# A change to a kernel

A Trainium2 kernel in Tile for eight cores. Each change is traced through the code before it is run; then its result is given, and at the end why.

## The inputs

From the reference program:

~~~python
D_MODEL = 1024
BATCH = 1
SEQ = 512
DEPTH = 2
N_A_LAYERS = DEPTH // 2
N_B_LAYERS = DEPTH - N_A_LAYERS
SSM_EXPAND = 2
SSM_D_INNER = SSM_EXPAND * D_MODEL
SSM_HEAD_DIM = 64
SSM_HEADS = SSM_D_INNER // SSM_HEAD_DIM
SSM_GROUPS = 4
SSM_HEADS_PER_GROUP = SSM_HEADS // SSM_GROUPS
SSM_STATE = 128
SSM_CONV = 4
SSM_CHUNK = 128
SSM_CONV_DIM = SSM_D_INNER + 2 * SSM_GROUPS * SSM_STATE
SSM_IN_DIM = 2 * SSM_D_INNER + 2 * SSM_GROUPS * SSM_STATE + SSM_HEADS
SB_HEADS = 16
SB_HEAD_DIM = 64
SB_WIDTH = SB_HEADS * SB_HEAD_DIM
SB_BLOCK = 128
D_FF = 2816
FFN_CONV = 3
PLE_DIM = 256
NORM_EPS = 1e-6
SSM_NORM_EPS = 1e-5
kernel_name = "yoco_mamba2_stickbreak_hybrid"
~~~

The reference program's inputs, by name, type and shape, before any split over the cores:

~~~text
x: bfloat16 [1, 512, 1024]
p: bfloat16 [2, 1, 512, 256]
attn_norm: bfloat16 [2, 1024]
ffn_norm: bfloat16 [2, 1024]
ple_norm: bfloat16 [2, 1024]
ssm_in_proj: bfloat16 [1, 1024, 5152]
ssm_conv_w: bfloat16 [1, 4, 3072]
ssm_conv_b: bfloat16 [1, 3072]
ssm_dt_bias: bfloat16 [1, 32]
ssm_a_log: bfloat16 [1, 32]
ssm_d: bfloat16 [1, 32]
ssm_norm: bfloat16 [1, 2048]
ssm_out_proj: bfloat16 [1, 2048, 1024]
kv_norm: bfloat16 [1024]
w_kv: bfloat16 [1024, 2048]
w_q: bfloat16 [1, 1024, 1024]
w_o: bfloat16 [1, 1024, 1024]
ffn_up: bfloat16 [2, 1024, 5632]
ffn_conv_w: bfloat16 [2, 3, 5632]
ffn_conv_b: bfloat16 [2, 5632]
ffn_down: bfloat16 [2, 2816, 1024]
ple_gate: bfloat16 [2, 1024, 1024]
ple_proj: bfloat16 [2, 256, 1024]
final_norm: bfloat16 [1024]
~~~

## The kernel

This version passes the check below.

~~~python
import numpy as np
import ml_dtypes
import concourse.bass as bass
from concourse import mybir
ALL8 = ("core_a", "core_b", "hbm")
G = [list(range(8))]
BF = mybir.dt.bfloat16
FH = mybir.dt.float16
F32 = mybir.dt.float32
A = mybir.ActivationFunctionType
OP = mybir.AluOpType
NCH = 2
TT = 4 // NCH
T = 128 * TT
N = 16 * TT
FW = 1026
def input_shard_spec():
    return {
        "ssm_dt_bias": (None, ALL8),
        "ssm_a_log": (None, ALL8),
        "ssm_d": (None, ALL8),
        "ssm_norm": (None, ALL8),
        "ssm_out_proj": (None, ALL8, None),
        "w_q": (None, None, ALL8),
        "w_o": (None, ALL8, None),
        "ffn_down": (None, ALL8, None),
    }
def _consts():
    i = np.arange(128)
    p, f = i[:, None], i[None, :]
    cols = {
        "ident": (p == f),
        "tri_le": (p <= f),
        "tri_gt": (p > f),
        "mask": np.where(p <= f, -1e30, 0.0),
        "pair": (p % 16 == f % 16) & (p // 32 == f // 32),
        "sel": (p % 16 == np.arange(16)[None, :]),
    }
    off, parts, o = {}, [], 0
    for k, v in cols.items():
        v = np.asarray(v, dtype=np.float32)
        off[k] = (o, v.shape[1])
        o += v.shape[1]
        parts.append(v)
    return off, np.concatenate(parts, axis=1).astype(ml_dtypes.bfloat16)
def kernel(tc, ins, outs):
    nc = tc.nc
    off, table = _consts()
    ctab = nc.inline_tensor(table, name="consts")
    pidv = nc.sync.partition_id()
    pid = nc.sync.snap(pidv)
    grp = nc.sync.snap(pidv // 2)
    out = outs[0]
    with tc.sbuf_pool(name="w", bufs=1) as W, tc.sbuf_pool(name="s", bufs=2) as S, tc.psum_pool(name="ps", bufs=8) as PS:
        def ps(shape, dt=F32):
            return PS.tile(shape, dt, name="ps", tag="ps")
        def wt(name, shape, dt=BF, tag=None):
            return W.tile(shape, dt, name=name, tag=tag or name)
        ld = nc.sync.dma_start
        qa = nc.scalar.dma_start
        qp = nc.gpsimd.dma_start
        xt = wt("xt", [128, 4, 1024])
        cst = wt("cst", [128, table.shape[1]])
        for t in range(4):
            qa(out=xt[:, t, :], in_=ins["x"][0, t * 128:(t + 1) * 128, :])
            if t == 1:
                qa(out=cst[:], in_=ctab[:, :])
        uni = wt("uni", [128, 2, 128])
        nc.gpsimd.memset(uni[:, 0], 1.0)
        nc.gpsimd.memset(uni[:, 1], 1.0 / 1024)
        def C(k):
            if k in ("ones", "mean"):
                return uni[:, 0 if k == "ones" else 1]
            o, w = off[k]
            return cst[:, o:o + w]
        prm = wt("prm", [66, 128])
        for nm, r in (("attn_norm", 0), ("ffn_norm", 16), ("ple_norm", 32)):
            qa(out=prm[r:r + 16, :], in_=ins[nm].rearrange("l (k p) -> (l k) p", p=128))
        for nm, r in (("kv_norm", 48), ("final_norm", 56)):
            qa(out=prm[r:r + 8, :], in_=ins[nm].rearrange("(k p) -> k p", p=128))
        qa(out=prm[64:66, :], in_=ins["ssm_norm"][0].rearrange("(i p) -> i p", p=128))
        hv = wt("hv", [128, 16])
        qp(out=hv[:, 0:4], in_=ins["ssm_dt_bias"][0:1, :].to_broadcast([128, 4]))
        qp(out=hv[:, 4:8], in_=ins["ssm_a_log"][0:1, :].to_broadcast([128, 4]))
        dsk = ins["ssm_d"][0].rearrange("(i h) -> h i", h=2)
        for h in range(2):
            qp(out=hv[h * 64:(h + 1) * 64, 8:10], in_=dsk[h:h + 1, :].to_broadcast([64, 2]))
        w_in = wt("w_in", [128, 8, 768])
        w_dt = wt("w_dt", [128, 8, 4])
        ipj = ins["ssm_in_proj"][0].rearrange("(k p) c -> p k c", p=128)
        ld(out=w_dt[:], in_=ipj[:, :, bass.ds(pid * 4 + 5120, 4)])
        ld(out=w_in[:, :, 256:384], in_=ipj[:, :, bass.ds(grp * 128 + 4096, 128)])
        ld(out=w_in[:, :, 384:512], in_=ipj[:, :, bass.ds(grp * 128 + 4608, 128)])
        ld(out=w_in[:, :, 0:256], in_=ipj[:, :, bass.ds(pid * 256 + 2048, 256)])
        cwr = wt("cwr", [5, 512])
        for r0, r1, src in ((0, 4, ins["ssm_conv_w"][0]), (4, 5, ins["ssm_conv_b"])):
            ld(out=cwr[r0:r1, 0:256], in_=src[:, bass.ds(pid * 256, 256)])
            ld(out=cwr[r0:r1, 256:512].rearrange("k (b n) -> k b n", b=2),
               in_=src[:, 2048:3072].rearrange("k (b m) -> k b m", b=2)[:, :, bass.ds(grp * 128, 128)])
        ld(out=w_in[:, :, 512:768], in_=ipj[:, :, bass.ds(pid * 256, 256)])
        w_out = wt("w_out", [128, 2, 1024])
        ld(out=w_out[:], in_=ins["ssm_out_proj"][0].rearrange("(i p) c -> p i c", p=128))
        xo, po = [], []
        for c in range(NCH):
            x_ = wt(f"xo{c}", [N, 1024], tag=f"xo{c}")
            ld(out=x_[:], in_=ins["x"][0, c * T:(c + 1) * T, :].rearrange("(t m) f -> t m f", m=128)[:, bass.ds(pid * 16, 16), :])
            xo.append(x_)
        fw = wt("fw", [8, 2, 352])
        ld(out=fw[0:6], in_=ins["ffn_conv_w"].rearrange("l k (g c) -> (l k) g c", g=2)[:, :, bass.ds(pid * 352, 352)])
        ld(out=fw[6:8], in_=ins["ffn_conv_b"].rearrange("l (g c) -> l g c", g=2)[:, :, bass.ds(pid * 352, 352)])
        w_up, w_dn, w_pg, w_pp = [], [], [], []
        def load_ffn(l):
            u = wt(f"w_up{l}", [128, 8, 704], tag=("w_up0", "w_in")[l])
            src = ins["ffn_up"][l].rearrange("(k p) c -> p k c", p=128)
            for k in range(0, 8, 4):
                for g in range(2):
                    ld(out=u[:, k:k + 4, g * 352:(g + 1) * 352], in_=src[:, k:k + 4, bass.ds(pid * 352 + g * 2816, 352)])
            w_up.append(u)
            d = wt(f"w_dn{l}", [128, 3, 1024], tag=("w_dn0", "w_qkv")[l])
            for j in range(3):
                n = 128 if j < 2 else 96
                ld(out=d[0:n, j, :], in_=ins["ffn_down"][l, j * 128:j * 128 + n, :])
            w_dn.append(d)
            g = wt(f"w_pg{l}", [128, 8, 1024], tag="w_pg")
            src = ins["ple_gate"][l].rearrange("(k p) c -> p k c", p=128)
            for k in range(0, 8, 2):
                ld(out=g[:, k:k + 2, :], in_=src[:, k:k + 2, :])
            w_pg.append(g)
            pp = wt(f"w_pp{l}", [128, 2, 1024])
            ld(out=pp[:], in_=ins["ple_proj"][l].rearrange("(k p) c -> p k c", p=128))
            w_pp.append(pp)
        load_ffn(0)
        for c in range(NCH):
            p_ = wt(f"po{c}", [N, 2, 256])
            for l in range(2):
                ld(out=p_[:, l, :], in_=ins["p"][l, 0, c * T:(c + 1) * T, :].rearrange("(t m) f -> t m f", m=128)[:, bass.ds(pid * 16, 16), :])
            po.append(p_)
        w_qkv = wt("w_qkv", [128, 8, 384])
        kvs = ins["w_kv"].rearrange("(k p) c -> p k c", p=128)
        ld(out=w_qkv[:, :, 0:128], in_=ins["w_q"][0].rearrange("(k p) c -> p k c", p=128))
        ld(out=w_qkv[:, :, 128:256], in_=kvs[:, :, bass.ds(pid * 128, 128)])
        ld(out=w_qkv[:, :, 256:384], in_=kvs[:, :, bass.ds(pid * 128 + 1024, 128)])
        wqh = wt("wqh", [128, 8, 384], FH, tag="xt")
        w_o = wt("w_o", [128, 1024])
        ld(out=w_o[:], in_=ins["w_o"][0])
        load_ffn(1)
        idh = wt("idh", [128, 128], FH)
        nc.gpsimd.tensor_copy(idh[:], C("ident"))
        prmT = wt("prmT", [128, 66], F32)
        pg64 = wt("pg64", [128, 24], F32)
        cwT = wt("cwT", [128, 4, 5], F32)
        hvf = wt("hvf", [128, 16], F32)
        aneg = wt("aneg", [128, 4], F32)
        fwT = wt("fwT", [128, 2, 3, 8], F32)
        dgc = wt("dgc", [128, 4, 4, 128], tag="dg1")
        dgD = wt("dgD", [128, 2, 128])
        w_outh = wt("w_outh", [128, 2, 1024], FH)
        dgf = []
        def params_a():
            pt = ps([128, 66], BF)
            nc.tensor.transpose(pt[:], prm[:], C("ident")[0:66, 0:66])
            nc.vector.tensor_copy(prmT[:], pt[:])
        def params_h():
            nc.vector.tensor_copy(hvf[:, 0:10], hv[:, 0:10])
            nc.scalar.activation(aneg[:], hvf[:, 4:8], A.Exp)
            nc.vector.tensor_scalar(aneg[:], aneg[:], -1.0, None, OP.mult)
        def params_b():
            pt = ps([128, 4, 5])
            for j in range(4):
                nc.tensor.matmul(pt[:, j, :], cwr[:, j * 128:(j + 1) * 128], C("ident")[0:5, 0:5], start=True, stop=True)
            nc.vector.tensor_copy(cwT[:], pt[:])
            for j in (2, 3, 0, 1):
                nc.gpsimd.tensor_tensor(dgc[:, j], C("ident").unsqueeze(1).to_broadcast([128, 4, 128]), cwT[:, j, 0:4].unsqueeze(2).to_broadcast([128, 4, 128]), OP.mult)
            nc.gpsimd.tensor_tensor(dgD[:], C("ident").unsqueeze(1).to_broadcast([128, 2, 128]), hvf[:, 8:10].unsqueeze(2).to_broadcast([128, 2, 128]), OP.mult)
            nc.gpsimd.tensor_scalar(pg64[:, 0:16], prmT[:, 32:48], 1.0 / 64, None, OP.mult)
            nc.gpsimd.tensor_scalar(pg64[:, 16:24], prmT[:, 56:64], 1.0 / 64, None, OP.mult)
        def out_params():
            for i in range(2):
                nc.gpsimd.tensor_scalar(w_outh[:, i, :], w_out[:, i, :], prmT[:, 64 + i:65 + i], None, OP.mult)
        def ffn_params():
            pt = ps([128, 2, 3, 8])
            for gv in range(2):
                for j in range(3):
                    n = 128 if j < 2 else 96
                    nc.tensor.matmul(pt[0:n, gv, j, :], fw[:, gv, j * 128:j * 128 + n], C("ident")[0:8, 0:8], start=True, stop=True)
            for p0, p1, j0, j1 in ((0, 128, 0, 2), (0, 96, 2, 3)):
                nc.vector.tensor_copy(fwT[p0:p1, :, j0:j1], pt[p0:p1, :, j0:j1])
        def ffn_diag(l):
            d = wt(f"dgf{l}", [128, 6, 3, 128], tag=f"dg{l}")
            for gv in range(2):
                for j in range(3):
                    n = 128 if j < 2 else 96
                    nc.gpsimd.tensor_tensor(d[0:n, gv * 3 + j], C("ident")[0:n].unsqueeze(1).to_broadcast([n, 3, 128]),
                                            fwT[0:n, gv, j, l * 3:l * 3 + 3].unsqueeze(2).to_broadcast([n, 3, 128]), OP.mult)
            dgf.append(d)
        def qkv_params():
            for k in range(8):
                nc.gpsimd.tensor_scalar(wqh[:, k, 0:128], w_qkv[:, k, 0:128], prmT[:, 8 + k:9 + k], 0.125, OP.mult, OP.mult)
                nc.gpsimd.tensor_scalar(wqh[:, k, 128:384], w_qkv[:, k, 128:384], prmT[:, 48 + k:49 + k], None, OP.mult)
        def gain(r):
            return prmT[:, r:r + 8]
        I32 = mybir.dt.int32
        def rsqrt(x, shape, out_=None):
            g = S.tile(shape, F32, name="rq_g")
            e = S.tile(shape, F32, name="rq_e")
            y = out_ if out_ is not None else S.tile(shape, F32, name="rq_y")
            nc.vector.tensor_scalar(g[:].bitcast(I32), x[:].bitcast(I32), -0.5, 1594952294.0, OP.mult, OP.add)
            nc.vector.tensor_tensor(e[:], g[:], g[:], OP.mult)
            nc.vector.tensor_tensor(e[:], e[:], x[:], OP.mult)
            nc.vector.scalar_tensor_tensor(e[:], in0=e[:], scalar=-2.25332035, in1=e[:], op0=OP.add, op1=OP.mult)
            nc.vector.scalar_tensor_tensor(y[:], in0=e[:], scalar=2.28252904, in1=g[:], op0=OP.add, op1=OP.mult)
            return y
        marks = {}
        def st(lat, need=(), **eng):
            return lat, need, eng
        def run(flows):
            free = {}
            live = []
            for f in flows:
                try:
                    live.append([f, 0.0, next(f)])
                except StopIteration:
                    pass
            while live:
                best = None
                for i, (f, ready, (lat, need, eng)) in enumerate(live):
                    if any(n not in marks for n in need):
                        continue
                    t0 = max([ready] + [marks[n] for n in need] + [free.get(e, 0.0) for e in eng])
                    if best is None or t0 < best[0] - 1e-9:
                        best = (t0, i)
                assert best is not None, [x[2] for x in live]
                t0, i = best
                f, _, (lat, need, eng) = live[i]
                for e, b in eng.items():
                    free[e] = t0 + b
                run.now = t0 + max([lat] + list(eng.values()))
                live[i][1] = run.now
                try:
                    live[i][2] = next(f)
                except StopIteration:
                    live.pop(i)
        def mark(k):
            marks[k] = run.now
        hx = [wt(f"hx{c}", [128, 8, T], FH, tag=f"agr_k{c}") for c in range(NCH)]
        def stage0(c):
            yield st(1.1, act=1.1 * (TT + 1) // 2, dve=1.1 * TT // 2)
            ss = S.tile([128, TT], F32, name="ss")
            for t in range(TT):
                xs = xt[:, c * TT + t, :]
                junk = W.tile([128, 1024], BF, name="junk", tag=f"dec{2 + t % 2}")
                if (c * TT + t) % 2 == 0:
                    nc.scalar.activation(junk[:], xs, A.Square, accum_out=ss[:, t:t + 1])
                else:
                    nc.vector.scalar_tensor_tensor(junk[:], in0=xs, scalar=1.0, in1=xs, op0=OP.mult, op1=OP.mult, accum_out=ss[:, t:t + 1])
            if c == 0:
                params_a()
            yield st(1.4 + 0.2 * TT, dve=1.0)
            nc.vector.tensor_scalar(ss[:], ss[:], 1.0 / 1024, 1e-6, OP.mult, OP.add)
            rs = rsqrt(ss, [128, TT])
            dg = S.tile([128, TT, 128], FH, name="dgx", tag="cd")
            for t in range(TT):
                nc.vector.tensor_scalar(dg[:, t, :], C("ident"), rs[:, t:t + 1], None, OP.mult)
            for t in range(TT):
                yield st(1.2, pe=0.6, act=0.7, dve=0.6)
                for hf in range(2):
                    pt = ps([128, 4, 128])
                    for k in range(4):
                        nc.tensor.matmul(pt[:, k, :], xt[:, c * TT + t, (hf * 4 + k) * 128:(hf * 4 + k + 1) * 128], dg[:, t, :], start=True, stop=True)
                    if hf == 0:
                        nc.vector.tensor_tensor(hx[c][:, 0:4, t * 128:(t + 1) * 128], pt[:], gain(0)[:, 0:4].unsqueeze(2).to_broadcast([128, 4, 128]), OP.mult)
                    else:
                        for k in range(4):
                            nc.scalar.mul(hx[c][:, 4 + k, t * 128:(t + 1) * 128], pt[:, k, :], gain(4)[:, k:k + 1])
        ux = [wt(f"ux{c}", [128, 4, 3 + T], FH, tag=f"uf{c}") for c in range(NCH)]
        xsl = [wt(f"xsl{c}", [128, 4, T], FH, tag=f"agr_f{c}") for c in range(NCH)]
        zs = [wt(f"zs{c}", [128, 2, T], FH, tag=f"rcv_d{c}") for c in range(NCH)]
        dtt = [wt(f"dtt{c}", [128, TT, 4], F32) for c in range(NCH)]
        ahl = [wt(f"ahl{c}", [128, 2, TT, 4]) for c in range(NCH)]
        eD, eA = {}, {}
        def decay(c):
            yield st(0.5, pe=0.3, dve=0.3)
            if c == 0:
                params_h()
            pd = ps([128, TT, 4])
            for t in range(TT):
                for k in range(8):
                    nc.tensor.matmul(pd[:, t, :], hx[c][:, k, t * 128:(t + 1) * 128], w_dt[:, k, :], start=(k == 0), stop=(k == 7))
            sh = [128, TT, 4]
            v, e, q, y, r = (S.tile(sh, F32, name=f"sp_{n}") for n in "veqyr")
            nc.vector.tensor_tensor(v[:], pd[:], hvf[:, 0:4].unsqueeze(1).to_broadcast(sh), OP.add)
            nc.vector.scalar_tensor_tensor(e[:], in0=v[:], scalar=-1.0, in1=v[:], op0=OP.mult, op1=OP.min)
            nc.scalar.activation(e[:], e[:], A.Exp)
            yield st(2.2, dve=1.2)
            nc.vector.tensor_scalar(q[:], e[:], -0.07330983, 0.25271385, OP.mult, OP.add)
            nc.vector.tensor_tensor(q[:], q[:], e[:], OP.mult)
            nc.vector.scalar_tensor_tensor(q[:], in0=q[:], scalar=-0.48601312, in1=e[:], op0=OP.add, op1=OP.mult)
            nc.vector.scalar_tensor_tensor(y[:], in0=q[:], scalar=0.99958982, in1=e[:], op0=OP.add, op1=OP.mult)
            nc.scalar.activation(r[:], y[:], A.Exp, scale=-1.0)
            nc.vector.scalar_tensor_tensor(r[:], in0=e[:], scalar=1.0, in1=r[:], op0=OP.add, op1=OP.mult)
            nc.vector.scalar_tensor_tensor(y[:], in0=y[:], scalar=-1.0, in1=r[:], op0=OP.add, op1=OP.add)
            nc.vector.scalar_tensor_tensor(dtt[c][:], in0=v[:], scalar=0.0, in1=y[:], op0=OP.max, op1=OP.add)
            ad = S.tile(sh, F32, name="ad")
            nc.vector.tensor_tensor(ad[:], dtt[c][:], aneg[:].unsqueeze(1).to_broadcast(sh), OP.mult)
            nc.vector.tensor_copy(ahl[c][:, 0], ad[:])
            nc.vector.tensor_tensor(ahl[c][:, 1], ad[:], ahl[c][:, 0], OP.subtract)
            for t in range(TT):
                yield st(0.8, dve=0.7)
                rhs = S.tile([128, 2, 4, 128], BF, name="rhs")
                for i in range(2):
                    nc.vector.tensor_tensor(rhs[:, i], C("tri_le").unsqueeze(1).to_broadcast([128, 4, 128]),
                                            ahl[c][:, i, t, :].unsqueeze(2).to_broadcast([128, 4, 128]), OP.mult)
                yield st(1.6, pe=1.0, act=1.0)
                both = wt(f"dec{c * TT + t}", [128, 2, 4, 128], FH)
                for nm, dd, mat, d in (("eD", eD, "tri_gt", both[:, 0]), ("eA", eA, "ones", both[:, 1])):
                    if nm == "eA" and c == 0 and t == 0:
                        continue
                    p = ps([128, 4, 128])
                    for i in range(2):
                        nc.tensor.matmul(p[:], C(mat), rhs[:, i], start=(i == 0), stop=(i == 1))
                    nc.scalar.activation(d, p[:], A.Exp)
                    dd[c, t] = d
            mark(f"dec{c}")
        PM = 0.53 * T / 1000
        def in_proj(c):
            alldec = [f"dec{i}" for i in range(NCH)]
            for j in (2, 3, 0, 1):
                yield st(8 * PM + 0.4, pe=8 * PM, dve=0.3, need=[f"hx{c}"] + ([f"ux{c - 1}"] if c else []))
                u = ux[c][:, j, :]
                if c == 0:
                    nc.gpsimd.memset(u[:, 0:3], 0.0)
                else:
                    nc.scalar.copy(u[:, 0:3], ux[c - 1][:, j, T:T + 3])
                p = ps([128, T])
                for k in range(8):
                    nc.tensor.matmul(p[:], w_in[:, k, j * 128:(j + 1) * 128], hx[c][:, k, :], start=(k == 0), stop=(k == 7))
                nc.vector.tensor_copy(u[:, 3:], p[:])
            mark(f"ux{c}")
            for j in (2, 3, 0, 1):
                yield st(0.5, pe=4 * PM, act=0.3, need=alldec + ["cw"])
                p = ps([128, T])
                for k in range(4):
                    nc.tensor.matmul(p[:], dgc[:, j, k, :], ux[c][:, j, k:k + T], start=(k == 0), stop=(k == 3))
                nc.scalar.activation(xsl[c][:, j, :], p[:], A.Silu, bias=cwT[:, j, 4:5])
            for j in range(2):
                yield st(8 * PM + 0.4, pe=8 * PM, act=0.3)
                p = ps([128, T])
                for k in range(8):
                    nc.tensor.matmul(p[:], w_in[:, k, 512 + j * 128:512 + (j + 1) * 128], hx[c][:, k, :], start=(k == 0), stop=(k == 7))
                nc.scalar.activation(zs[c][:, j, :], p[:], A.Silu)
        state = wt("state", [128, 4, 64], F32)
        stateb = wt("stateb", [128, 4, 64], FH)
        snd1 = [wt(f"snd1{c}", [128, TT, FW], FH, tag=f"snd{c}") for c in range(NCH)]
        rcv1 = [wt(f"rcv1{c}", [128, TT, FW], FH, tag=f"rcv_o{c}") for c in range(NCH)]
        def ssd(c, t):
            first, last = (c == 0 and t == 0), (c == NCH - 1 and t == TT - 1)
            it = c * TT + t
            sl = slice(t * 128, (t + 1) * 128)
            Bt, Ct = xsl[c][:, 2, sl], xsl[c][:, 3, sl]
            yield st(1.3, pe=0.3, dve=0.9, act=0.2, pool=1.1)
            if not first:
                cd = S.tile([128, 4, 128], FH, name="cd")
                nc.vector.tensor_tensor(cd[:], eA[c, t], Ct.unsqueeze(1).to_broadcast([128, 4, 128]), OP.mult)
            pC = ps([128, 128])
            nc.tensor.matmul(pC[:], Bt, Ct, start=True, stop=True)
            pt = ps([128, 384], FH)
            for j in (0, 1, 2):
                nc.tensor.transpose(pt[:, j * 128:(j + 1) * 128], xsl[c][:, j, sl], idh[:])
            cbm = S.tile([128, 128], FH, name="cbm")
            nc.vector.tensor_tensor(cbm[:], pC[:], C("tri_le"), OP.mult)
            xr = S.tile([128, 4, 64], FH, name="xr")
            nc.vector.tensor_tensor(xr[:], pt[:, 0:256].rearrange("p (h d) -> p h d", h=4), dtt[c][:, t, :].unsqueeze(2).to_broadcast([128, 4, 64]), OP.mult)
            M = S.tile([128, 4, 128], FH, name="M")
            nc.vector.tensor_tensor(M[:], eD[c, t], cbm[:].unsqueeze(1).to_broadcast([128, 4, 128]), OP.mult)
            if not last:
                bt = S.tile([128, 128], FH, name="bt", tag="xr2")
                nc.scalar.copy(bt[:], pt[:, 256:384])
                yield st(0.9, pe=0.15, dve=0.8, act=0.2, need=[f"ssd{it - 1}"] if it else [])
                xrd = S.tile([128, 4, 64], FH, name="xrd", tag="hn")
                nc.vector.tensor_tensor(xrd[:], xr[:], eD[c, t][:, :, 127:128].to_broadcast([128, 4, 64]), OP.mult)
                pS = ps([128, 4, 64])
                nc.tensor.matmul(pS[:], bt[:], xrd[:], start=True, stop=True)
            yield st(0.6, pe=0.6, dve=0.4, need=[f"ssd{it - 1}"] if it else [])
            py = ps([128, 2, 128])
            for i in range(2):
                nc.tensor.matmul(py[:, i, :], dgD[:, i, :], xsl[c][:, i, sl], start=True, stop=False)
                for h in (2 * i, 2 * i + 1):
                    o = py[(h % 2) * 64:(h % 2) * 64 + 64, i, :]
                    nc.tensor.matmul(o, xr[:, h, :], M[:, h, :], start=False, stop=first)
                    if not first:
                        nc.tensor.matmul(o, stateb[:, h, :], cd[:, h, :], start=False, stop=True)
            g = S.tile([128, 2, 128], FH, name="g")
            nc.vector.tensor_tensor(g[:], py[:], zs[c][:, :, sl], OP.mult)
            if not last:
                if first:
                    nc.vector.tensor_copy(state[:], pS[:])
                else:
                    nc.vector.tensor_tensor(state[:], state[:], eA[c, t][:, :, 127:128].to_broadcast([128, 4, 64]), OP.mult)
                    nc.vector.tensor_tensor(state[:], state[:], pS[:], OP.add)
                nc.vector.tensor_copy(stateb[:], state[:])
            mark(f"ssd{it}")
            yield st(1.5, pe=1.1, dve=1.0, act=0.8)
            g2 = S.tile([128, 2, 128], BF, name="g2")
            nc.scalar.activation(g2[:], g[:], A.Square)
            for hf in range(2):
                p = ps([128, 512])
                for i in range(2):
                    nc.tensor.matmul(p[:], g[:, i, :], w_outh[:, i, hf * 512:(hf + 1) * 512], start=(i == 0), stop=(i == 1))
                if hf == 0:
                    nc.scalar.copy(snd1[c][:, t, 0:512], p[:])
                else:
                    nc.vector.tensor_copy(snd1[c][:, t, 512:1024], p[:])
            pq = ps([128, 2])
            for i in range(2):
                nc.tensor.matmul(pq[:, 0:1], g2[:, i, :], C("ones")[:, 0:1], start=(i == 0), stop=(i == 1))
            s2 = snd1[c][:, t, 1024:1026].bitcast(BF)
            nc.vector.tensor_copy(s2[:, 0:1], pq[:, 0:1])
            nc.vector.tensor_tensor(s2[:, 1:2], pq[:, 0:1], s2[:, 0:1], OP.subtract)
        XT = 2.6 + 0.003 * T
        def a2a(c, snd, rcv):
            with tc.collective(replica_groups=G, shared_outs=[rcv[:]], sems=1, stream=f"c{c}") as cc:
                inc = cc.remote_dma_broadcast_einops(rcv[:].rearrange("p t f -> p (t f)"), snd[:].rearrange("p t f -> p (t f)"),
                                                     remote_sem=cc.sems[0], rearrange="R (S a) f -> S (R a) f")
                cc.wait_inc(cc.sems[0], inc, acquire=[rcv[:]])
        def gather(c, snd, rcv):
            with tc.collective(replica_groups=G, shared_outs=[rcv], sems=1, stream=f"c{c}") as cc:
                inc = cc.remote_dma_broadcast_einops(rcv, snd, remote_sem=cc.sems[0], repeat="R p f -> S p R f")
                cc.wait_inc(cc.sems[0], inc, acquire=[rcv])
        h = [wt(f"h{c}", [128, 8, N], F32) for c in range(NCH)]
        def fold(c, rcv, sel, residual):
            hp = ps([128, 8, N])
            for k in range(8):
                if residual == "x":
                    nc.tensor.matmul(hp[:, k, :], xo[c][:, k * 128:(k + 1) * 128], C("ident")[0:N, 0:N], start=True, stop=False)
                for t in range(TT):
                    nc.tensor.matmul(hp[:, k, t * 16:(t + 1) * 16], rcv[:, t, k * 128:(k + 1) * 128], sel[:, t, :] if sel is not None else C("sel"),
                                     start=(residual != "x"), stop=(residual != "x" or t == TT - 1))
            if residual == "x":
                nc.vector.tensor_copy(h[c][:], hp[:])
            else:
                nc.vector.tensor_tensor(h[c][:], h[c][:], hp[:], OP.add)
        def fold1(c):
            yield st(2.2, pe=0.1, dve=1.3)
            pr = ps([128, TT])
            for i in range(2):
                nc.tensor.matmul(pr[:], C("pair"), rcv1[c][:, :, 1024 + i:1025 + i].bitcast(BF)[:, :, 0], start=(i == 0), stop=(i == 1))
            rs = S.tile([128, TT], F32, name="rs1")
            nc.vector.tensor_scalar(rs[:], pr[:], 1.0 / 512, 1e-5, OP.mult, OP.add)
            rs = rsqrt(rs, [128, TT])
            sel = S.tile([128, TT, 16], FH, name="selr")
            for t in range(TT):
                nc.vector.tensor_scalar(sel[:, t, :], C("sel"), rs[:, t:t + 1], None, OP.mult)
            yield st(1.0, pe=0.4, dve=0.3)
            fold(c, rcv1[c], sel, "x")
        def sumsq(c):
            sq = S.tile([128, 8, N], BF, name="sq")
            nc.scalar.activation(sq[:], h[c][:], A.Square)
            return sq
        def rowscale(c, sq, scale=1.0):
            pr = ps([128, N])
            for k in range(8):
                nc.tensor.matmul(pr[:], C("mean"), sq[:, k, :], start=(k == 0), stop=(k == 7))
            rs = S.tile([128, N], F32, name="rs")
            nc.vector.tensor_scalar(rs[:], pr[:], scale ** -2, 1e-6 * scale ** -2, OP.mult, OP.add)
            return rsqrt(rs, [128, N])
        agb = {}
        def norm_gather(c, nm, grow):
            snd = wt(f"ags_{nm}{c}", [128, 8, N], FH)
            rcv = wt(f"agr_{nm}{c}", [128, 8, 8, N], FH, tag=f"agr_{nm[0]}{c}")
            yield st(2.8, pe=0.15, act=0.3, dve=1.5)
            sq = sumsq(c)
            src = h[c]
            if grow is not None:
                src = S.tile([128, 8, N], F32, name="hg")
                nc.gpsimd.tensor_tensor(src[:], h[c][:], gain(grow).unsqueeze(2).to_broadcast([128, 8, N]), OP.mult)
            rs = rowscale(c, sq)
            nc.vector.tensor_tensor(snd[:], src[:], rs[:].unsqueeze(1).to_broadcast([128, 8, N]), OP.mult)
            gather(c, snd[:].rearrange("p k n -> p (k n)"), rcv[:].rearrange("p r k n -> p r (k n)"))
            agb[nm, c] = rcv
            yield st(XT)
        def mov(nm, c, k):
            return agb[nm, c][:, :, k, :].rearrange("p r (t a) -> p t r a", t=TT)
        uf = [[wt(f"uf{l}{c}", [128, 6, 2 + T], FH, tag=f"uf{c}") for c in range(NCH)] for l in range(2)]
        act = [[wt(f"act{l}{c}", [128, 3, T], FH, tag=f"act{c}") for c in range(NCH)] for l in range(2)]
        def ffn(l, c, nm):
            def up(j, gv):
                n = 128 if j < 2 else 96
                u = uf[l][c][0:n, gv * 3 + j, :]
                if c == 0:
                    nc.gpsimd.memset(u[:, 0:2], 0.0)
                else:
                    nc.scalar.copy(u[:, 0:2], uf[l][c - 1][0:n, gv * 3 + j, T:T + 2])
                p = ps([128, T])
                for k in range(8):
                    nc.tensor.matmul(p[0:n, :].rearrange("p (t r a) -> p t r a", t=TT, r=8), w_up[l][:, k, gv * 352 + j * 128:gv * 352 + j * 128 + n], mov(nm, c, k), start=(k == 0), stop=(k == 7))
                if gv == 0:
                    nc.scalar.copy(u[:, 2:], p[0:n, :])
                else:
                    nc.vector.tensor_copy(u[:, 2:], p[0:n, :])
            def conv(j, gv):
                n = 128 if j < 2 else 96
                p = ps([128, T])
                for k in range(3):
                    nc.tensor.matmul(p[0:n, :], dgf[l][0:n, gv * 3 + j, k, 0:n], uf[l][c][0:n, gv * 3 + j, k:k + T], start=(k == 0), stop=(k == 2))
                return p
            def glu(j):
                n = 128 if j < 2 else 96
                pg = conv(j, 0)
                pv = conv(j, 1)
                sg = S.tile([128, T], FH, name="sg")
                nc.scalar.activation(sg[0:n], pg[0:n, :], A.Silu, bias=fwT[0:n, 0, j, 6 + l:7 + l])
                nc.vector.scalar_tensor_tensor(act[l][c][0:n, j, :], in0=pv[0:n, :], scalar=fwT[0:n, 1, j, 6 + l:7 + l], in1=sg[0:n], op0=OP.add, op1=OP.mult)
            for j in range(3):
                for gv in range(2):
                    yield st(8 * PM, pe=8 * PM, act=0.3 * (1 - gv), dve=0.3 * gv, need=[f"uf{l}{c - 1}"] if c else [])
                    up(j, gv)
                if j == 2:
                    mark(f"uf{l}{c}")
                if j:
                    yield st(6 * PM, pe=6 * PM, act=0.3, dve=0.4)
                    glu(j - 1)
            yield st(6 * PM + 0.7, pe=6 * PM, act=0.3, dve=0.4)
            glu(2)
        def proj_send(c, nm, parts):
            snd = wt(f"snd_{nm}{c}", [128, TT, 1024], FH, tag=f"snd{c}")
            rcv = wt(f"rcv_{nm}{c}", [128, TT, 1024], FH, tag=f"rcv_{nm[:2]}{c}")
            for t in range(TT):
                yield st(len(parts) * 0.52 + 0.3, pe=len(parts) * 0.52, act=0.5, dve=0.6)
                for hf in range(2):
                    p = ps([128, 512])
                    for i, (lhs, rhs) in enumerate(parts):
                        nc.tensor.matmul(p[:], lhs(t), rhs(hf), start=(i == 0), stop=(i == len(parts) - 1))
                    if hf == 0:
                        nc.scalar.copy(snd[:, t, 0:512], p[:])
                    else:
                        nc.vector.tensor_copy(snd[:, t, 512:1024], p[:])
            a2a(c, snd, rcv)
            yield st(XT + 0.6)
            return rcv
        def ffn_down(l, c):
            parts = []
            for j in range(3):
                n = 128 if j < 2 else 96
                parts.append((lambda t, j=j, n=n: act[l][c][0:n, j, t * 128:(t + 1) * 128],
                              lambda hf, j=j, n=n: w_dn[l][0:n, j, hf * 512:(hf + 1) * 512]))
            return (yield from proj_send(c, f"dn{l}", parts))
        pj = {}
        def ple_proj(l, c):
            yield st(1.5, pe=0.5, act=0.5)
            pt = ps([128, 2, N], BF)
            for k in range(2):
                nc.tensor.transpose(pt[:, k, :], po[c][:, l, k * 128:(k + 1) * 128], C("ident")[0:N, 0:N])
            pT = S.tile([128, 2, N], FH, name="pT")
            nc.scalar.copy(pT[:], pt[:])
            pp = ps([128, 8, N])
            for j in range(8):
                for k in range(2):
                    nc.tensor.matmul(pp[:, j, :], w_pp[l][:, k, j * 128:(j + 1) * 128], pT[:, k, :], start=(k == 0), stop=(k == 1))
            r = wt(f"pj{l}{c}", [128, 8, N], FH)
            nc.scalar.mul(r[:], pp[:], 0.5)
            pj[l, c] = r
        def ple(l, c, rcv):
            yield st(1.6, pe=0.3, act=0.3, dve=0.7)
            fold(c, rcv, None, "h")
            hn = S.tile([128, 8, N], FH, name="hn", tag="hn")
            nc.vector.tensor_tensor(hn[:], h[c][:], pg64[:, 8 * l:8 * l + 8].unsqueeze(2).to_broadcast([128, 8, N]), OP.mult)
            sq = sumsq(c)
            hp = S.tile([128, 8, N], F32, name="hp")
            nc.gpsimd.tensor_tensor(hp[:], h[c][:], pj[l, c][:], OP.add)
            yield st(2.2, pe=64 * 0.06 * N / 64 + 0.3, dve=1.2)
            rs = rowscale(c, sq, 64.0)
            pg = ps([128, 8, N])
            for j in range(8):
                for k in range(8):
                    nc.tensor.matmul(pg[:, j, :], w_pg[l][:, k, j * 128:(j + 1) * 128], hn[:, k, :], start=(k == 0), stop=(k == 7))
            yield st(1.7, dve=0.8, act=0.3)
            tg = S.tile([128, 8, N], F32, name="tg", tag="hg")
            nc.vector.tensor_tensor(tg[:], pg[:], rs[:].unsqueeze(1).to_broadcast([128, 8, N]), OP.mult)
            th = S.tile([128, 8, N], FH, name="thp")
            nc.scalar.activation(th[:], tg[:], A.Tanh, scale=0.5)
            nc.vector.tensor_tensor(th[:], th[:], pj[l, c][:], OP.mult)
            nc.vector.tensor_tensor(h[c][:], hp[:], th[:], OP.add)
        qT = [wt(f"qT{c}", [128, T], FH) for c in range(NCH)]
        kT = wt("kT", [128, 512], FH)
        vv = wt("vv", [128, 4, 128], FH)
        oT = [wt(f"oT{c}", [128, T], FH) for c in range(NCH)]
        def qkv(c):
            vT = S.tile([128, T], FH, name="vT", tag="sg")
            for j, dst in ((0, qT[c][:]), (1, kT[:, c * T:(c + 1) * T]), (2, vT[:])):
                yield st(8 * PM, pe=8 * PM, act=0.3)
                p = ps([128, T])
                for k in range(8):
                    nc.tensor.matmul(p[:].rearrange("p (t r a) -> p t r a", t=TT, r=8), wqh[:, k, j * 128:(j + 1) * 128], mov("kv", c, k), start=(k == 0), stop=(k == 7))
                nc.scalar.copy(dst, p[:])
            yield st(0.8, pe=0.1 * TT, dve=0.3)
            pv = ps([128, TT, 128], FH)
            for t in range(TT):
                nc.tensor.transpose(pv[:, t, :], vT[:, t * 128:(t + 1) * 128], idh[:])
            nc.vector.tensor_copy(vv[:, c * TT:(c + 1) * TT, :], pv[:])
            mark(f"kv{c}")
        def attn(c):
            units = [(t, q_) for t in range(TT) for q_ in range(2)]
            LL = {t: (c * TT + t + 1) * 128 for t in range(TT)}
            wvs = {}
            for u in units:
                t, q_ = u
                L, hs = LL[t], slice(q_ * 64, q_ * 64 + 64)
                yield st(1.0 if u != units[-1] else 2.5, pe=0.3, act=2 * L * 0.001 + 0.2, dve=L * 0.0034 + 0.2, need=[f"kv{c - 1}"] if c else [])
                pz = ps([128, 512])
                nc.tensor.matmul(pz[:, 0:L], qT[c][hs, t * 128:(t + 1) * 128], kT[hs, 0:L], start=True, stop=False)
                nc.tensor.matmul(pz[:, L - 128:L], C("ident"), C("mask"), start=False, stop=True)
                kp = W.tile([128, 512], F32, name="kp", tag=f"dec{units.index(u) % 2}")
                nc.scalar.activation(kp[:, 0:L], pz[:, 0:L], A.Tanh, scale=0.5)
                nc.scalar.activation(kp[:, 0:L], kp[:, 0:L], A.Copy, bias=0.5, scale=-0.5)
                P = W.tile([128, 513], F32, name="P", tag=f"dec{2 + units.index(u) % 2}")
                nc.gpsimd.memset(P[:, L:L + 1], 1.0)
                nc.vector.tensor_tensor_scan(P[:, 0:L][:, ::-1], kp[:, 0:L][:, ::-1], kp[:, 0:L][:, ::-1], 1.0, OP.mult, OP.bypass)
                wv = W.tile([128, 512], FH, name="wv", tag=f"wv{units.index(u) % 4}")
                nc.vector.tensor_tensor(wv[:, 0:L], P[:, 1:L + 1], P[:, 0:L], OP.subtract)
                wvs[u] = wv
            po_ = ps([128, T])
            for u in units:
                t, q_ = u
                nb, hs = LL[t] // 128, slice(q_ * 64, q_ * 64 + 64)
                yield st(0.8 if u != units[-1] else 1.6, pe=0.14 * nb, act=0.5)
                pw = ps([128, 4, 128], FH)
                for b in range(nb):
                    nc.tensor.transpose(pw[:, b, :], wvs[u][:, b * 128:(b + 1) * 128], idh[:])
                wT = S.tile([128, 4, 128], FH, name="wT")
                nc.scalar.copy(wT[:, 0:nb], pw[:, 0:nb])
                for b in range(nb):
                    nc.tensor.matmul(po_[hs, t * 128:(t + 1) * 128], vv[:, b, hs], wT[:, b, :], start=(b == 0), stop=(b == nb - 1))
            nc.vector.tensor_copy(oT[c][:], po_[:])
            return (yield from proj_send(c, "o", [(lambda t: oT[c][:, t * 128:(t + 1) * 128], lambda hf: w_o[:, hf * 512:(hf + 1) * 512])]))
        def final(c):
            yield st(1.5, pe=0.4, dve=0.4, act=0.3)
            hn = S.tile([128, 8, N], FH, name="hn", tag="hn")
            nc.vector.tensor_tensor(hn[:], h[c][:], pg64[:, 16:24].unsqueeze(2).to_broadcast([128, 8, N]), OP.mult)
            sq = sumsq(c)
            pr = ps([N, 1])
            for k in range(8):
                nc.tensor.matmul(pr[:], sq[:, k, :], C("mean")[:, 0:1], start=(k == 0), stop=(k == 7))
            pt = ps([N, 1024], FH)
            for k in range(8):
                nc.tensor.transpose(pt[:, k * 128:(k + 1) * 128], hn[:, k, :], idh[:])
            yield st(2.2, act=0.6, dve=1.8)
            rs = S.tile([N, 1], F32, name="rsf")
            nc.vector.tensor_scalar(rs[:], pr[:], 1.0 / 4096, 1e-6 / 4096, OP.mult, OP.add)
            rs = rsqrt(rs, [N, 1])
            snd = wt(f"fs{c}", [N, 1024], BF, tag=f"xo{c}")
            rcv = wt(f"fr{c}", [N, 8, 1024], tag=("w_up0", "w_in", "xt", "w_pg")[c])
            nc.scalar.mul(snd[:, 0:512], pt[:, 0:512], rs[:, 0:1])
            nc.vector.tensor_scalar(snd[:, 512:1024], pt[:, 512:1024], rs[:, 0:1], None, OP.mult)
            gather(c, snd[:], rcv[:])
            for t in range(TT):
                tt = c * TT + t
                nc.sync.dma_start(out=out[0, tt * 128:(tt + 1) * 128, :].rearrange("(r a) f -> a r f", r=8), in_=rcv[t * 16:(t + 1) * 16])
        def chunk(c):
            yield from in_proj(c)
            for t in range(TT):
                yield from ssd(c, t)
            a2a(c, snd1[c], rcv1[c])
            yield from ple_proj(0, c)
            yield st(XT - 1.5)
            yield from fold1(c)
            yield from norm_gather(c, "f0", 16)
            yield from ffn(0, c, "f0")
            r = yield from ffn_down(0, c)
            yield from ple(0, c, r)
            yield from norm_gather(c, "kv", None)
            yield from qkv(c)
            r = yield from attn(c)
            yield st(0.6, pe=0.3, dve=0.3)
            fold(c, r, None, "h")
            yield from norm_gather(c, "f1", 24)
            yield from ffn(1, c, "f1")
            r = yield from ffn_down(1, c)
            yield from ple(1, c, r)
            yield from final(c)
        def pre(c):
            yield from stage0(c)
            mark(f"hx{c}")
            yield from decay(c)
        def prep():
            yield st(0.5, pe=0.2, dve=0.3, need=[f"hx{NCH - 1}"])
            params_b()
            mark("cw")
            yield st(2.0, need=[f"dec{NCH - 1}"])
            out_params()
            yield st(6.0)
            yield st(0.5, pe=0.2, dve=0.2)
            ffn_params()
            ffn_diag(0)
            yield st(1.0, need=[f"ssd{NCH * TT - 1}"])
            ffn_diag(1)
            yield st(1.0, need=["uf00"])
            qkv_params()
            yield st(1.0, need=["uf00"])
            for c in range(NCH):
                yield from ple_proj(1, c)
        run.now = 0.0
        with tc.manual_schedule(engines={mybir.EngineType.PE, mybir.EngineType.Activation, mybir.EngineType.DVE}):
            run([pre(c) for c in range(NCH)] + [chunk(c) for c in range(NCH)] + [prep()])
~~~

## The check

Each version is built for the chip and then run in the instruction-level simulator with its race detector on. The run must end, and the outputs must be finite and agree with the reference within bounds. A version can fail by a data race, a semaphore race, a deadlock, NaN or inf, wrong values, a read of memory that it has not written, or a refusal by the build. The simulator fills memory that was never written with NaN and refuses most reads of bytes that still belong to an earlier tile. Tile gives a tile its slot at its first write; tiles of one tag take their slots in the order in which the code first writes them, while other ready work may be reordered; a deadlock over slots is found when the kernel is built. The race detector takes semaphore waits and drains, with what follows from them, as order. Queue order serves between TensorE's matmuls and transposes, except in the row-tile case below; on another engine it does not order a compute instruction's write after an earlier compute instruction's read, whatever the distance. It also counts as data races, when nothing orders them, two engines on one PSUM bank and 32-partition quadrant, reads included; two matmuls from different row tiles of one tiling mode into one bank and quadrant; and two Pool instructions in which different Q7 cores both read or both write the same 16 partitions, the cores being counted from each operand's start partition. A wait on an engine's compute instruction covers its earlier compute instructions. Most reads of SBUF or PSUM bytes last written under another tensor's name are refused, padding included.

## Change 1, to the kernel above

~~~diff
--- before.py
+++ after.py
@@ -61,9 +61,9 @@
         qp = nc.gpsimd.dma_start
         xt = wt("xt", [128, 4, 1024])
         cst = wt("cst", [128, table.shape[1]])
-        for t in range(4):
-            qa(out=xt[:, t, :], in_=ins["x"][0, t * 128:(t + 1) * 128, :])
-            if t == 1:
+        for t0, t1 in ((0, 1), (1, 2), (2, 4)):
+            qa(out=xt[:, t0:t1, :], in_=ins["x"][0, t0 * 128:t1 * 128, :].rearrange("(t p) f -> p t f", p=128))
+            if t1 == 2:
                 qa(out=cst[:], in_=ctab[:, :])
         uni = wt("uni", [128, 2, 128])
         nc.gpsimd.memset(uni[:, 0], 1.0)
@@ -74,17 +74,23 @@
             o, w = off[k]
             return cst[:, o:o + w]
         prm = wt("prm", [66, 128])
-        for nm, r in (("attn_norm", 0), ("ffn_norm", 16), ("ple_norm", 32)):
-            qa(out=prm[r:r + 16, :], in_=ins[nm].rearrange("l (k p) -> (l k) p", p=128))
-        for nm, r in (("kv_norm", 48), ("final_norm", 56)):
-            qa(out=prm[r:r + 8, :], in_=ins[nm].rearrange("(k p) -> k p", p=128))
-        qa(out=prm[64:66, :], in_=ins["ssm_norm"][0].rearrange("(i p) -> i p", p=128))
         hv = wt("hv", [128, 16])
+        cwr = wt("cwr", [5, 512])
+        qp(out=prm[0:16, :], in_=ins["attn_norm"].rearrange("l (k p) -> (l k) p", p=128))
         qp(out=hv[:, 0:4], in_=ins["ssm_dt_bias"][0:1, :].to_broadcast([128, 4]))
         qp(out=hv[:, 4:8], in_=ins["ssm_a_log"][0:1, :].to_broadcast([128, 4]))
-        dsk = ins["ssm_d"][0].rearrange("(i h) -> h i", h=2)
-        for h in range(2):
-            qp(out=hv[h * 64:(h + 1) * 64, 8:10], in_=dsk[h:h + 1, :].to_broadcast([64, 2]))
+        ppid = nc.gpsimd.partition_id()
+        pid_p, grp_p = nc.gpsimd.snap(ppid), nc.gpsimd.snap(ppid // 2)
+        for r0, r1, src in ((0, 4, ins["ssm_conv_w"][0]), (4, 5, ins["ssm_conv_b"])):
+            qp(out=cwr[r0:r1, 0:256], in_=src[:, bass.ds(pid_p * 256, 256)])
+            qp(out=cwr[r0:r1, 256:512].rearrange("k (b n) -> k b n", b=2),
+               in_=src[:, 2048:3072].rearrange("k (b m) -> k b m", b=2)[:, :, bass.ds(grp_p * 128, 128)])
+        qp(out=hv[:, 8:12], in_=ins["ssm_d"][0:1, :].to_broadcast([128, 4]))
+        for nm, r in (("ffn_norm", 16), ("ple_norm", 32)):
+            qp(out=prm[r:r + 16, :], in_=ins[nm].rearrange("l (k p) -> (l k) p", p=128))
+        for nm, r in (("kv_norm", 48), ("final_norm", 56)):
+            qp(out=prm[r:r + 8, :], in_=ins[nm].rearrange("(k p) -> k p", p=128))
+        qp(out=prm[64:66, :], in_=ins["ssm_norm"][0].rearrange("(i p) -> i p", p=128))
         w_in = wt("w_in", [128, 8, 768])
         w_dt = wt("w_dt", [128, 8, 4])
         ipj = ins["ssm_in_proj"][0].rearrange("(k p) c -> p k c", p=128)
@@ -92,11 +98,6 @@
         ld(out=w_in[:, :, 256:384], in_=ipj[:, :, bass.ds(grp * 128 + 4096, 128)])
         ld(out=w_in[:, :, 384:512], in_=ipj[:, :, bass.ds(grp * 128 + 4608, 128)])
         ld(out=w_in[:, :, 0:256], in_=ipj[:, :, bass.ds(pid * 256 + 2048, 256)])
-        cwr = wt("cwr", [5, 512])
-        for r0, r1, src in ((0, 4, ins["ssm_conv_w"][0]), (4, 5, ins["ssm_conv_b"])):
-            ld(out=cwr[r0:r1, 0:256], in_=src[:, bass.ds(pid * 256, 256)])
-            ld(out=cwr[r0:r1, 256:512].rearrange("k (b n) -> k b n", b=2),
-               in_=src[:, 2048:3072].rearrange("k (b m) -> k b m", b=2)[:, :, bass.ds(grp * 128, 128)])
         ld(out=w_in[:, :, 512:768], in_=ipj[:, :, bass.ds(pid * 256, 256)])
         w_out = wt("w_out", [128, 2, 1024])
         ld(out=w_out[:], in_=ins["ssm_out_proj"][0].rearrange("(i p) c -> p i c", p=128))
@@ -156,12 +157,12 @@
         dgD = wt("dgD", [128, 2, 128])
         w_outh = wt("w_outh", [128, 2, 1024], FH)
         dgf = []
-        def params_a():
-            pt = ps([128, 66], BF)
-            nc.tensor.transpose(pt[:], prm[:], C("ident")[0:66, 0:66])
-            nc.vector.tensor_copy(prmT[:], pt[:])
+        def params_a(n, skip=0):
+            pt = ps([128, n], BF)
+            nc.tensor.transpose(pt[:], prm[0:n, :], C("ident")[0:n, 0:n])
+            nc.vector.tensor_copy(prmT[:, skip:n], pt[:, skip:n])
         def params_h():
-            nc.vector.tensor_copy(hvf[:, 0:10], hv[:, 0:10])
+            nc.vector.tensor_copy(hvf[:, 0:8], hv[:, 0:8])
             nc.scalar.activation(aneg[:], hvf[:, 4:8], A.Exp)
             nc.vector.tensor_scalar(aneg[:], aneg[:], -1.0, None, OP.mult)
         def params_b():
@@ -171,12 +172,15 @@
             nc.vector.tensor_copy(cwT[:], pt[:])
             for j in (2, 3, 0, 1):
                 nc.gpsimd.tensor_tensor(dgc[:, j], C("ident").unsqueeze(1).to_broadcast([128, 4, 128]), cwT[:, j, 0:4].unsqueeze(2).to_broadcast([128, 4, 128]), OP.mult)
+            for h in range(2):
+                nc.gpsimd.tensor_copy(hvf[h * 64:(h + 1) * 64, 8:10], hv[h * 64:(h + 1) * 64, 8:12].rearrange("p (i h) -> p h i", h=2)[:, h, :])
             nc.gpsimd.tensor_tensor(dgD[:], C("ident").unsqueeze(1).to_broadcast([128, 2, 128]), hvf[:, 8:10].unsqueeze(2).to_broadcast([128, 2, 128]), OP.mult)
+        def out_params():
+            params_a(66, 16)
             nc.gpsimd.tensor_scalar(pg64[:, 0:16], prmT[:, 32:48], 1.0 / 64, None, OP.mult)
             nc.gpsimd.tensor_scalar(pg64[:, 16:24], prmT[:, 56:64], 1.0 / 64, None, OP.mult)
-        def out_params():
             for i in range(2):
-                nc.gpsimd.tensor_scalar(w_outh[:, i, :], w_out[:, i, :], prmT[:, 64 + i:65 + i], None, OP.mult)
+                nc.scalar.mul(w_outh[:, i, :], w_out[:, i, :], prmT[:, 64 + i:65 + i])
         def ffn_params():
             pt = ps([128, 2, 3, 8])
             for gv in range(2):
@@ -254,7 +258,7 @@
                 else:
                     nc.vector.scalar_tensor_tensor(junk[:], in0=xs, scalar=1.0, in1=xs, op0=OP.mult, op1=OP.mult, accum_out=ss[:, t:t + 1])
             if c == 0:
-                params_a()
+                params_a(16)
             yield st(1.4 + 0.2 * TT, dve=1.0)
             nc.vector.tensor_scalar(ss[:], ss[:], 1.0 / 1024, 1e-6, OP.mult, OP.add)
             rs = rsqrt(ss, [128, TT])
@@ -682,10 +686,10 @@
             mark(f"hx{c}")
             yield from decay(c)
         def prep():
-            yield st(0.5, pe=0.2, dve=0.3, need=[f"hx{NCH - 1}"])
+            yield st(0.5, pe=0.2, dve=0.3, need=["hx0"])
             params_b()
             mark("cw")
-            yield st(2.0, need=[f"dec{NCH - 1}"])
+            yield st(3.0, pe=0.1, act=2.0, dve=0.2, need=["ux0"])
             out_params()
             yield st(6.0)
             yield st(0.5, pe=0.2, dve=0.2)
~~~

### Trace

**Step 1. Hunks in order.**
- `xt` load: four DMAs become three; the last covers t = 2 and 3.
- `prm`, `hv`, `cwr`: loads move to the Pool queue with `pid_p`, `grp_p`. `hv[:, 8:12]` takes all four `ssm_d` values.
- The old `cwr` loads on sync go.
- `params_a(n, skip)`: one PSUM tile [128, n]; writes `prmT[:, skip:n]`.
- `params_h`: columns 0:8 only.
- `params_b`: two Pool copies fill `hvf[.., 8:10]`; the `pg64` writes leave.
- `out_params`: transposes 66 rows, writes `pg64`, and writes `w_outh` on ScalarE.
- `stage0` calls `params_a(16)`.
- `prep`: first need becomes `hx0`; the `out_params` step becomes `st(3.0, pe=0.1, act=2.0, dve=0.2, need=["ux0"])`.

**Step 2. `xt` and `cwr`.** With `(t p) f -> p t f`, p=128, rows 256..511 land as t = 2, 3, the old places. `t1 == 2` holds on the second trip only, so `cst` is loaded once. `cwr` is [5, 512] with the same slices; the ids are snapped on the engine that uses them. Rows 0:4 and 4:5, columns 0:256 and 256:512, are all covered. These close.

**Step 3. `hv` and D.** The shard holds 32/8 = 4 heads. Formerly row half h, column i held d[2i+h]. Now `rearrange("p (i h) -> p h i", h=2)[:, h, :]` picks columns 8+h and 10+h, which are d[h] and d[2+h]. Same values. `dgD` reads `hvf[:, 8:10]` after both copies write it.

**Step 4. Pool cores.** The copy at partitions 64:128 starts at 64, so counted from the operand start, cores 0–3 serve it, while a full-height `dgc` product has cores 4–7 there. Is that a race? `dgD` depends on the copy through `hvf`, so that pair has a wait. The earlier `dgc` products share no bytes with the copy: one side reads `cst` and `cwT`, the other `hv`. Under a reading of the rule by partition alone the pair could count if nothing orders it; by bytes it does not. This stays a possible B, unsettled.

**Step 5. `prmT` coverage.** `params_a(16)` writes columns 0:16, and `gain(0)` and `gain(4)` read 0:8. Columns 16:66, `pg64` and `w_outh` now all come from `out_params`. Transposing `prm[0:n]` with an n-by-n identity is legal, and `nc.scalar.mul` with a [128,1] fp32 scale is an ordinary ScalarE form.

**Step 6. When is `out_params` emitted?** `ssd` reads `w_outh` in its last step: `nc.tensor.matmul(p[:], g[:, i, :], w_outh[:, i, ...])`. No `need` ties that step to `out_params`; only the order made by `run` does. A flow wins on `t0 < best[0] - 1e-9`, so a tie goes to the earlier flow, and `prep()` is last. Before the change its step named no engine, so it started at `dec1` regardless of load. Now it must find PE, ACT and DVE free and win strictly. `run` has to be worked by hand.

**Step 7. `run` up to `cw`.** Here PM = 0.53·256/1000 = 0.13568, 8PM = 1.085, 4PM = 0.543. The floor divisions give act = dve = 1.0 in the first stage.
- `stage0`: t0 = 0 and 1.0; second steps 2.0 and 3.0; transposes 4.0, 4.8, 5.5, 6.2. So hx0 = 6.7, hx1 = 7.4, PE free 6.8.
- decay(0) 6.8; in_proj(0) 7.1; decay(0) second 7.4; decay(1) 8.6; in_proj(0) 8.9; decay(1) second 9.2; rhs(0) 10.4; in_proj(0) 11.1; rhs(1) 11.4; the `both` steps 12.185 and 13.185; rhs(0) 13.785; in_proj(0) fourth 14.485. `prep` ties at 7.1, 8.6, 8.9, 10.4, 11.1, 12.185, 13.185 and 14.485 and loses each.
- ux0 = 15.971. rhs(1) 14.785; `both` at 15.571 and 16.571; dec1 = 18.171. chunk(1) in_proj first at 17.571, PE free 18.656.
- chunk(0) is held by `need=alldec + ["cw"]`, and chunk(1) is ready only at 19.056, so `prep` wins at 18.656. cw = 19.156, and `prep` is ready for `out_params` at 19.156.

**Step 8. From there to the first use of `w_outh`.**
- chunk(1) 19.056, PE free 20.141. chunk(0) and `prep` tie at 20.141; chunk(0) wins.
- Four convs: a conv's latency is max(0.5, 0.543), equal to its PE time, so chunk(0) is ready exactly as PE frees: 20.141, 20.684, 21.227, 21.769. `prep` ties and loses.
- zs 22.312; PE free 23.398; chunk(1) is ready and ties with `prep`, winning. zs second 24.483; chunk(1) fourth 25.569; PE free 26.654.
- ssd(0,0) first step at 26.654 (ready 25.969) beats `prep` in a tie; DVE is held to 27.554.
- chunk(1) convs 27.054 and 27.597, the second a tie against `prep`.
- ssd second step 28.139, tie; DVE to 28.939, ACT to 28.339. chunk(1) convs 28.339 and 28.882, while `prep` is held by DVE to 28.939. PE free 29.425.
- ssd third step, ready 29.039, at 29.425, tie; PE and ready both 30.025.
- ssd fourth step at 30.025: chunk(0), chunk(1) and `prep` tie; chunk(0) wins.

That fourth step emits the matmuls on `w_outh` while `out_params` has not run.

**Step 9. Does anything save the read?** `w_outh = wt("w_outh", [128, 2, 1024], FH)` only names the tile. Its single writer is `nc.scalar.mul(w_outh[:, i, :], ...)` inside `out_params`. Tile gathers dependencies from the code as emitted, so the matmul has no producer and the later `mul` becomes a write after it. The tile has not even a slot, which comes with its first write. How the builder words this is not in the printed lines: a read of unwritten memory is the plain description, while a stall over the slot or a build refusal are other shapes of it.

**Step 10. Weighing.** Loads, D layout and parameter columns close. The Pool start at 64 is a possible race. The read of `w_outh` ahead of its writer follows from the emission order, which is fixed when the kernel is traced, so it holds on every schedule and ranks first. The forecast is a read of memory never written, with residual doubt over the hand simulation and over how the builder reports it.

Verdict before the run: it reads memory that it has not written, or goes out of bounds (chance of passing: 10 in 100).

### Result

The version read memory that it had not written, or went out of bounds.

~~~text
concourse.bass_interp.WorkerFailure: Worker process crashed during simulation: 1 (exit code 1), 2 (exit code 1), 3 (exit code 1), 4 (exit code 1), 5 (exit code 1), 6 (exit code 1), 7 (exit code 1), 8 (exit code 1)
Worker 1 raised RuntimeError: Attempt to read data for sbuf tensor w_outh_203 (id: 40) accessed memory that's uninitialized
(The other workers' errors are in this exception's `raised`, and on stderr.)
~~~

## Trying a fix

Steps 8 and 9 found it: worker 1's `w_outh_203` (id 40) is the `w_outh` that the fourth ssd step reads before `out_params`. A mark there and a matching `need` order them. Step 4's Pool copies, one of them at partition 64, are moved too, to VectorE.

~~~diff
--- before.py
+++ after.py
@@ -174,5 +174,5 @@
                 nc.gpsimd.tensor_tensor(dgc[:, j], C("ident").unsqueeze(1).to_broadcast([128, 4, 128]), cwT[:, j, 0:4].unsqueeze(2).to_broadcast([128, 4, 128]), OP.mult)
             for h in range(2):
-                nc.gpsimd.tensor_copy(hvf[h * 64:(h + 1) * 64, 8:10], hv[h * 64:(h + 1) * 64, 8:12].rearrange("p (i h) -> p h i", h=2)[:, h, :])
+                nc.vector.tensor_copy(hvf[h * 64:(h + 1) * 64, 8:10], hv[h * 64:(h + 1) * 64, 8:12].rearrange("p (i h) -> p h i", h=2)[:, h, :])
             nc.gpsimd.tensor_tensor(dgD[:], C("ident").unsqueeze(1).to_broadcast([128, 2, 128]), hvf[:, 8:10].unsqueeze(2).to_broadcast([128, 2, 128]), OP.mult)
         def out_params():
@@ -404,5 +404,5 @@
                 nc.vector.tensor_copy(stateb[:], state[:])
             mark(f"ssd{it}")
-            yield st(1.5, pe=1.1, dve=1.0, act=0.8)
+            yield st(1.5, pe=1.1, dve=1.0, act=0.8, need=["wo"])
             g2 = S.tile([128, 2, 128], BF, name="g2")
             nc.scalar.activation(g2[:], g[:], A.Square)
@@ -692,4 +692,5 @@
             yield st(3.0, pe=0.1, act=2.0, dve=0.2, need=["ux0"])
             out_params()
+            mark("wo")
             yield st(6.0)
             yield st(0.5, pe=0.2, dve=0.2)
~~~

`prep` needs only `ux0` before it marks `wo`, so `run` cannot lock, and every reader of `w_outh`, `pg64` and the later `prmT` columns follows the mark. The VectorE copies leave all Pool compute starting at partition 0. `ffn_params` now comes later, near 43 in the modelled time, against a first `ffn` step near 54. What remains is a fault elsewhere in the moved loads, or a PSUM slot order. Chance of passing: 85 in 100.

The patched version passed the check.

The run confirms that `mark("wo")` with its `need` cures the read; the patched version was not run on a chip. The VectorE hunk was not tested alone and gives up the Pool copies. Two forecast claims are too wide: "needs only `ux0`" omits `hx0`, and "every reader" omits `out_params`, which reads `prmT` before the mark. `ffn` still reads `fwT` and `dgf` with no mark from `prep`.

## Why change 1 failed

The order of the code that `run` emits decides which access comes first, because Tile tracks dependencies as instructions are traced. In the passing kernel no mark tied the reader to `out_params`; that step came first because it named no engine and its estimated start was earlier.

A chip would be harmed too, by the code: the out-projection would multiply by whatever bytes lay there (not run).

The trace in hindsight. The forecast was right. Steps 6 to 9 decided it, and step 8's times recount correctly up to the three-way tie at 30.025.

Two statements are false. Step 1 says that the `hv` loads move to the Pool queue, but the kernel already issued them with `qp`; only the `prm` and `cwr` loads move, and only those of `cwr` use `pid_p` and `grp_p`. Step 6 says of the old `out_params` step that "it started at `dec1` regardless of load". `dec1` is 18.171, but that flow was ready only after `params_b`, so the step started at 19.156.

Step 9 left open how the fault would be reported; the message settles it as an uninitialized read in simulation, not a build stall. Step 4's doubt about the Pool copy starting at partition 64 is not settled by the patched version, which moves both copies to VectorE.

To carry over. When the engine costs, latency or `need` of a step that writes a shared tile change in a hand-made emission order, replay the scheduler, ties included, up to the first step that reads the tile. Where only estimated times keep the writer first, the order can hold, as in the passing kernel, but a `need` mark makes it independent of them.
